# A change to a kernel

A Trainium2 kernel in Tile. Each change is traced through the code before it is run; then its result is given, and at the end why.

## The inputs

From the reference program:

~~~python
D_MODEL = 1024
BATCH = 1
SEQ = 512
DEPTH = 1
CHUNK = 64
N_MEM = 256
N_MIXERS = 3
MIXER_W = D_MODEL
GDN_DK = 128
GDN_DV = 128
GDN_HEADS = MIXER_W // GDN_DV
GDN_KW = GDN_HEADS * GDN_DK
GDN_VW = GDN_HEADS * GDN_DV
GDN_QKV = 2 * GDN_KW + GDN_VW
CONV_K = 4
ML_DQK = 64
ML_DV = 128
ML_HEADS = MIXER_W // ML_DV
ML_KW = ML_HEADS * ML_DQK
ML_VW = ML_HEADS * ML_DV
SB_DH = 64
SB_HEADS = MIXER_W // SB_DH
SB_W = SB_HEADS * SB_DH
SB_BLOCK = 128
MEM_HEADS = 4
MEM_DH = 128
MEM_W = MEM_HEADS * MEM_DH
MIX_W = MIXER_W + MEM_W
GDN_IN = GDN_QKV + GDN_VW + 2 * GDN_HEADS + MEM_W
ML_IN = 2 * ML_KW + 2 * ML_VW + 2 * ML_HEADS + MEM_W
SB_IN = 3 * SB_W + MEM_W
D_FF = -(-8 * D_MODEL // (3 * 256)) * 256
N_GDN = (DEPTH + 2) // N_MIXERS
N_ML = (DEPTH + 1) // N_MIXERS
N_SB = DEPTH // N_MIXERS
EPS = 1e-6
DEPTH_2 = 2
N_HEADS = 16
N_KV_GROUPS = 2
HEADS_PER_GROUP = N_HEADS // N_KV_GROUPS
HEAD_DIM = 64
N_KV_PARTS = 6
N_BRANCH = 3
L_CMP = 32
STRIDE_CMP = 16
L_SLC = 64
def setup_inputs(seed=0):
    out = dict(first_inputs(seed))
    for name, value in second_inputs(seed + 1).items():
        if name != "x":
            out[name + "_2"] = value
    return out
def setup_inputs(seed=0):
    import zlib
    import numpy as np
    out = dict(_drawn_inputs(seed))
    spreads = {}
    factors = {'mem_norm': 8.0,
     'norm_post_mix': 3.124,
     'norm_pre_ffn': 2.921,
     'norm_post_ffn': 4.241,
     'gdn_out_norm': 3.266,
     'a_norm_2': 2.773,
     'a_pw1_b_2': 6.736,
     'a_dw_b_2': 3.74,
     'a_ln_b_2': 7.18,
     'a_pw2_b_2': 4.327,
     'kv_norm_2': 4.971,
     'cmp_pos_k_2': 8.0,
     'cmp_pos_v_2': 3.985,
     'b_norm_2': 8.0}
    for name, (base, spread) in spreads.items():
        noise = np.random.default_rng([zlib.crc32(name.encode()), seed]).standard_normal(out[name].shape)
        drawn = base * np.exp(spread * noise) if base else spread * noise
        out[name] = __import__('jax').numpy.asarray(drawn.astype(out[name].dtype))
    for name, factor in factors.items():
        out[name] = (out[name] * factor).astype(out[name].dtype)
    return out
~~~

## The kernel

This version passes the check below. Parts that the changes do not touch are left out, as marked.

~~~python
from contextlib import ExitStack
import numpy as np
import concourse.bass as bass
import concourse.tile as tile
from concourse import mybir
from concourse._compat import with_exitstack
F32 = mybir.dt.float32
F32R = mybir.dt.float32r
BF16 = mybir.dt.bfloat16
AF = mybir.ActivationFunctionType
ALU = mybir.AluOpType
AX = mybir.AxisListType
PSUM = bass.MemoryType.PSUM
P = 128
S = 512
D = 1024
KD = D // P
FF = 2816
KF = FF // P
NH = 8
NB = S // P
EPS = 1e-6
NEG = -1e30
NQH = 16
CMP = 31
C_ID, C_TRI, C_DM, C_LV = 0, 128, 256, 512
C_SL, C_POS, C_CPOS, C_CM, C_VA, C_CAUS = 1408, 1424, 1936, 1968, 2096, 2100
C_M16, C_I16 = 2228, 2356
C_ALL = 2372
def constants():
# ... lines 31 to 40 left out
    hi = (sl.view(np.uint32) & np.uint32(0xFFFFF000)).view(np.float32)
    lo = sl - hi
    for h in range(NQH):
        r = 64 if h % 2 == 0 else 0
        c[r, C_SL + h] = hi[h]
        c[r + 1, C_SL + h] = lo[h]
    c[:, C_POS:C_POS + S] = np.arange(S) - 256
    c[:, C_CPOS:C_CPOS + 32] = 16 * np.arange(32) + 31 - 256
    for qb in range(NB):
        ok = (16 * np.arange(32)[None, :] + 31 <= qb * P + row) & (np.arange(32)[None, :] < CMP)
        c[:, C_CM + 32 * qb:C_CM + 32 * (qb + 1)] = np.where(ok, 0.0, NEG)
        c[:, C_VA + qb] = qb * P + i >= 31
    c[:, C_CAUS:C_CAUS + P] = np.where(col > row, NEG, 0.0)
# ... lines 54 to 68 stand in the diff
    psg = ctx.enter_context(tc.tile_pool(name="psg", bufs=4, space=PSUM))
    pso = ctx.enter_context(tc.tile_pool(name="pso", bufs=1, space=PSUM))
    def slot(name, dt=F32):
        return act.tile([P, S], dt, tag="s", name=name)
    def bank(name):
        return psg.tile([P, S], F32, tag="g", name=name)
    def small(name, w, tag="sm"):
        one = tag in ("vr", "cpr", "w2", "cht", "ch", "ckt", "cp2")
        return (sm1 if one else sm).tile([P, w], F32, tag=f"{tag}{w}", name=name)
    V, A, T, G = nc.vector, nc.scalar, nc.tensor, nc.gpsimd
    cst = const.tile([P, 256], F32, name="cst")
    nc.scalar.dma_start(out=cst, in_=I["cst"][:, 0:256])
    ident, triu = cst[:, 0:P], cst[:, P:2 * P]
# ... lines 82 to 88 left out
        ps = bank(f"p_{name}")
# ... lines 90 to 93 left out
    def split(name, src, scale=None):
        hi, lo = slot(name + "h", F32R), slot(name + "l", F32R)
        if scale is None:
            A.copy(hi, src)
            V.tensor_tensor(lo, src, hi.bitcast(F32), ALU.subtract)
        else:
            A.activation(hi, src, AF.Copy, scale=scale)
            V.scalar_tensor_tensor(lo, src, scale, hi.bitcast(F32), ALU.mult, ALU.subtract)
        return hi, lo
    def weights(name, W, k0, nk, c0, w, pad=None):
        raw = wraw.tile([P, 1024], F32, tag="raw", name=f"{name}_r")
        hi = whi.tile([P, 1024], F32R, tag="hi", name=f"{name}_h")
        lo = wlo.tile([P, 1024], F32R, tag="lo", name=f"{name}_l")
        n = nk * (pad or w)
        raw, hi, lo = (t[:, 0:n].rearrange("p (k c) -> p k c", k=nk) for t in (raw, hi, lo))
        if pad:
            V.memset(raw[:, :, w:pad], 0.0)
        nc.sync.dma_start(out=raw[:, :, 0:w],
                          in_=W[k0 * P:(k0 + nk) * P, c0:c0 + w].rearrange("(k p) c -> p k c", p=P))
        A.copy(hi, raw)
        V.tensor_tensor(lo, raw, hi.bitcast(F32), ALU.subtract)
        return hi, lo
    def prod(ps, wh, wl, x, first, last):
        xh, xl = x
        T.matmul(ps, wh, xh, start=first, stop=False)
        T.matmul(ps, wh, xl, start=False, stop=False)
        T.matmul(ps, wl, xh, start=False, stop=last)
    def ksplit(kt, cnt):
# ... lines 122 to 156 stand in the diff
                V.tensor_tensor(self.acc, self.acc, sq, ALU.add)
        def rstd(self, n=D):
            ps = bank(self.name + "p")
            T.matmul(ps, ones, self.acc, start=True, stop=True)
            t = slot(self.name + "t")
            A.activation(t, ps, AF.Sqrt, bias=epst, scale=1.0 / n)
# ... lines 163 to 168 stand in the diff
        for b in range(nb):
            ss = small(f"{name}ss{b}", 2, "xss")
            tt = []
            for hf in range(2):
                t = slot(f"{name}{b}_{hf}")
                eng.dma_start(out=t, in_=src[b * P:(b + 1) * P, hf * S:(hf + 1) * S])
                s2 = slot(f"{name}q{b}_{hf}")
                A.activation(s2, t, AF.Square, accum_out=ss[:, hf:hf + 1])
                tt.append(t)
            rm = small(f"{name}r{b}", 1, "xr")
            V.tensor_tensor(rm, ss[:, 0:1], ss[:, 1:2], ALU.add)
            A.activation(rm, rm, AF.Sqrt, bias=epst, scale=1.0 / D)
            V.reciprocal(rm, rm)
            for t in tt:
                V.tensor_scalar(t, t, rm, None, ALU.mult)
            res.append(tt)
        return res
    xn = rows_normed("x", I["x"], NB, nc.sync)
    xs = []
    for c in range(KD):
        ps = bank(f"xt{c}")
# ... lines 190 to 199 stand in the diff
    abn = const.tile([P, NB, 2, NH], F32, name="abn")
    A.copy(abn.rearrange("p a b c -> p (a b c)"), ps[:, 0:64])
    dtb = const.tile([P, 2, NH], F32, name="dtb")
    nc.gpsimd.dma_start(out=dtb[:, 0, :], in_=I["gdn_dt_bias"].partition_broadcast(P))
    nc.gpsimd.dma_start(out=dtb[:, 1, :], in_=I["gdn_a_log"].partition_broadcast(P))
    V.tensor_tensor(abn[:, :, 0, :], abn[:, :, 0, :], dtb[:, 0, :].unsqueeze(1).to_broadcast([P, NB, NH]), ALU.add)
# ... lines 206 to 209 left out
    l1p = const.tile([P, NB, 2, NH], F32, name="l1p")
    A.activation(l1p.rearrange("p a b c -> p (a b c)"), mag, AF.Ln, bias=1.0)
    gd = const.tile([P, NB, NH], F32, name="gd")
    V.scalar_tensor_tensor(gd, abn[:, :, 0, :], 0.0, l1p[:, :, 0, :], ALU.max, ALU.add)
    lb = const.tile([P, NB, NH], F32, name="lb")
    V.scalar_tensor_tensor(lb, abn[:, :, 1, :], 0.0, l1p[:, :, 1, :], ALU.min, ALU.subtract)
    beta = const.tile([P, NB, NH], F32, name="beta")
    A.activation(beta, lb, AF.Exp)
    A.activation(dtb[:, 1, :], dtb[:, 1, :], AF.Exp)
    V.scalar_tensor_tensor(gd, gd, -1.0, dtb[:, 1, :].unsqueeze(1).to_broadcast([P, NB, NH]), ALU.mult, ALU.mult)
    ps = bank("Gp")
    T.matmul(ps[:, 0:32], triu, gd.rearrange("p a b -> p (a b)"), start=True, stop=True)
    T.matmul(ps[:, 32:64], ones, gd.rearrange("p a b -> p (a b)"), start=True, stop=True)
    Gc = const.tile([P, 2, NB, NH], F32, name="Gc")
    A.copy(Gc.rearrange("p x a b -> p (x a b)"), ps[:, 0:64])
    gl = const.tile([P, NB, NH], F32, name="gl")
    A.activation(gl, Gc[:, 1], AF.Exp)
    dump("G", Gc.rearrange("p x a b -> p (x a b)"))
# ... lines 228 to 230 left out
    nc.gpsimd.dma_start(out=dm.rearrange("p a b -> p (a b)"), in_=I["cst"][:, C_DM:C_DM + 256])
    lv = const.tile([P, 2, P], F32, name="lv")
    nc.gpsimd.dma_start(out=lv.rearrange("p a b -> p (a b)"), in_=I["cst"][:, C_LV + 4 * P:C_LV + 6 * P])
    m16 = const.tile([P, P], F32, name="m16")
    nc.gpsimd.dma_start(out=m16, in_=I["cst"][:, C_M16:C_M16 + P])
    i16 = const.tile([P, 16], F32, name="i16")
    nc.gpsimd.dma_start(out=i16, in_=I["cst"][:, C_I16:C_I16 + 16])
    def v4(t):
        return t.rearrange("p (c i) -> p c i", i=P)
    def bl(t, c):
# ... lines 241 to 249 stand in the diff
                if nm != "z":
                    A.activation(t, ps, AF.Copy, scale=cvw[3][:, ct:ct + 1])
                    for d in (1, 2, 3):
                        V.scalar_tensor_tensor(t[:, d:], ps[:, 0:S - d], cvw[3 - d][:, ct:ct + 1], t[:, d:],
                                               ALU.mult, ALU.add)
                A.activation(t, ps if nm == "z" else t, AF.Silu)
# ... lines 256 to 262 stand in the diff
        for i, (nm, t) in enumerate((("k", kT), ("q", qT), ("v", vT))):
            ps = bank(f"nat{nm}{h}")
            for c in range(NB):
                T.transpose(bl(ps, c), bl(t, c), ident)
            nat[nm] = ps
            if nm != "v":
                s2 = slot(f"sq{nm}{h}")
                A.activation(s2, ps, AF.Square)
                V.tensor_reduce(ss[:, 4 * i:4 * i + 4], v4(s2), AX.X, ALU.add)
# ... lines 272 to 277 stand in the diff
        cs = sm.tile([P, 5, NB], F32, tag="cs", name=f"cs{h}")
        bj, aL, aP, ea, ek = (cs[:, i, :] for i in range(5))
        V.tensor_tensor(bj, Gc[:, 0, :, h], lr[:, 0:4], ALU.subtract)
        V.tensor_tensor(aL, lb[:, :, h], lr[:, 0:4], ALU.add)
        V.tensor_tensor(aL, aL, Gc[:, 0, :, h], ALU.add)
        V.scalar_tensor_tensor(aP, lr[:, 4:8], -0.5 * float(np.log(128.0)), Gc[:, 0, :, h], ALU.add, ALU.add)
        V.tensor_tensor(ek, Gc[:, 1, :, h], bj, ALU.subtract)
# ... lines 285 to 288 left out
        V.tensor_tensor(v4(kg), v4(nat["k"]), cbc(ek), ALU.mult)
        mats = []
        for i, (nm, col, mv) in enumerate((("L", aL, kT), ("P", aP, qT))):
            pb = bank(f"pb{nm}{h}")
            for c in range(NB):
                T.transpose(bl(pb, c), col[:, c:c + 1].to_broadcast([P, P]), ident)
            dd = slot(f"dd{nm}{h}")
            for c in range(NB):
                V.scalar_tensor_tensor(bl(dd, c), bl(pb, c), bj[:, c:c + 1], dm[:, i, :], ALU.subtract, ALU.add)
            A.activation(dd, dd, AF.Exp)
            if i == 1:
                eq = slot(f"eq{h}")
                A.activation(eq, pb, AF.Exp)
                V.tensor_tensor(eq, eq, qT, ALU.mult)
            pk = bank(f"pk{nm}{h}")
            for c in range(NB):
# ... lines 305 to 314 stand in the diff
        V.tensor_copy(xc, i16.unsqueeze(1).to_broadcast([P, NB, 16]))
        for i in range(15, 0, -1):
            w = 16 - i
            br = sm.tile([P, NB, 16], F32, tag="br", name=f"br{h}_{i}")
# ... lines 319 to 329 stand in the diff
            py = bank(f"py{h}_{l}")
            for c in range(NB):
# ... lines 332 to 360 stand in the diff
            pc = bank(f"pc{h}_{c}")
            if Sst is not None:
# ... lines 363 to 373 stand in the diff
            if c < NB - 1:
                T.matmul(pc[:, 2 * P:3 * P], bl(kg, c), vn, start=True, stop=True)
                Sn = small(f"S{h}_{c}", P, "S")
                if Sst is None:
                    V.tensor_copy(Sn, pc[:, 2 * P:3 * P])
# ... lines 379 to 387 stand in the diff
        A.activation(rs, rs, AF.Exp, scale=-0.5)
# ... lines 389 to 446 stand in the diff
                T.matmul(ps[:, 256 * i:256 * (i + 1)], bl(qm[h], 2 * qp + i), mkh, start=True, stop=True)
            nm = small(f"mnm{h}_{qp}", 2, "mnm")
            V.tensor_reduce(nm, ps.rearrange("p (a b) -> p a b", b=256), AX.X, ALU.max)
            V.tensor_scalar(nm, nm, -sc, None, ALU.mult)
            p = slot(f"mp{h}_{qp}")
            den = small(f"mden{h}_{qp}", 2, "mden")
            for i in range(2):
                A.activation(p[:, 256 * i:256 * (i + 1)], ps[:, 256 * i:256 * (i + 1)], AF.Exp,
                             bias=nm[:, i:i + 1], scale=sc, accum_out=den[:, i:i + 1])
            V.reciprocal(den, den)
# ... lines 457 to 473 stand in the diff
            t = slot(f"{name}v{m}")
# ... lines 475 to 481 stand in the diff
            V.scalar_tensor_tensor(yv[m], yv[m], g[:, m:m + 1], r, ALU.mult, ALU.mult)
            V.tensor_tensor(yv[m], yv[m], h_old[m], ALU.add)
            nx.append(split(f"{name}x{m}", yv[m], g_next[:, m:m + 1]))
            sn.add(yv[m])
        return yv, nx, sn.rstd()
    def plain_add(name, W, xin, h_old, g_next, bias=None, extra=None):
        hn, nx, sn = [], [], Sq(name + "n")
        nx2 = []
        def ev(m, ps):
            t = slot(f"{name}v{m}")
            if bias is None:
                V.tensor_tensor(t, ps, h_old[m], ALU.add)
            else:
                V.scalar_tensor_tensor(t, ps, bias[:, m:m + 1], h_old[m], ALU.add, ALU.add)
            hn.append(t)
# ... lines 497 to 503 stand in the diff
        def ev(m, ps):
            j, i = divmod(m, 4)
            if i < 2:
                t = slot(f"{name}g{m}")
                V.tensor_tensor(t, ps, r, ALU.mult)
                A.activation(t, t, AF.Silu)
                gate[i] = t
            else:
                t = gate[i - 2]
# ... lines 513 to 537 stand in the diff
    for m in range(KD):
        dump(f"h1_{m}", hT[m])
    hid = ffn_in("f1", I["w_ffn_in"], xs, r)
    g_po = colvec(I["norm_post_ffn"], KD, "g_po")
    g_a = colvec(I["a_norm_2"], KD, "g_a")
    hT, xs, r = normed_add("f2", I["w_ffn_out"], hid, g_po, hT, g_a)
    for m in range(KD):
        dump(f"h2_{m}", hT[m])
    b1 = colvec(I["a_pw1_b_2"], 16, "b1")
    dwb = colvec(I["a_dw_b_2"], KD, "dwb")
    lng, lnb = colvec(I["a_ln_g_2"], KD, "lng"), colvec(I["a_ln_b_2"], KD, "lnb")
# ... lines 549 to 556 stand in the diff
        T.transpose(ps[:, 0:31], (dwr if c < 4 else dwr2)[0:31, (c % 4) * P:(c % 4 + 1) * P], ident[0:31, 0:31])
        A.copy(dww[:, c, 0:31], ps[:, 0:31])
    sig, cv = {}, []
    sums = {}
    def ev_pw1(m, ps):
# ... lines 562 to 570 left out
        V.scalar_tensor_tensor(t, t, b1[:, c:c + 1], sig[c], ALU.add, ALU.mult)
        acc = slot(f"dw{c}")
        V.tensor_scalar(acc, t, dww[:, c, 30:31], dwb[:, c:c + 1], ALU.mult, ALU.add)
        for d in range(1, 31):
            V.scalar_tensor_tensor(acc[:, d:], t[:, 0:S - d], dww[:, c, 30 - d:31 - d], acc[:, d:], ALU.mult, ALU.add)
        if c == 0:
            ps = bank("lnk")
            T.matmul(ps, ones, acc, start=True, stop=True)
            k = slot("lnk")
            A.activation(k, ps, AF.Copy, scale=1.0 / P)
            sums["k"] = k
        V.tensor_tensor(acc, acc, sums["k"], ALU.subtract)
        cv.append(acc)
        if c == 0:
            sums["s"] = slot("lns")
            V.tensor_copy(sums["s"], acc)
            sums["q"] = Sq("lnq")
# ... lines 588 to 597 stand in the diff
    A.activation(mu, ps, AF.Copy, scale=1.0 / D)
    mu2 = slot("mu2")
    A.activation(mu2, mu, AF.Square)
    ps = bank("lnv")
    T.matmul(ps, ones, sums["q"].acc, start=True, stop=True)
    V.scalar_tensor_tensor(mu2, ps, 1.0 / D, mu2, ALU.mult, ALU.subtract)
    A.activation(mu2, mu2, AF.Sqrt, bias=epst)
    rl = slot("rl")
    V.reciprocal(rl, mu2)
    xs = []
    for c in range(KD):
        V.tensor_tensor(cv[c], cv[c], mu, ALU.subtract)
        V.scalar_tensor_tensor(cv[c], cv[c], lng[:, c:c + 1], rl, ALU.mult, ALU.mult)
        A.activation(cv[c], cv[c], AF.Silu, bias=lnb[:, c:c + 1])
        xs.append(split(f"lx{c}", cv[c]))
    g_f0 = colvec(I["ffn_norm_2"][0], KD, "g_f0")
    hT, xs, sn = plain_add("p2", I["a_pw2_w_2"], xs, hT, g_f0, bias=b2)
    for m in range(KD):
        dump(f"h3_{m}", hT[m])
    hid = ffn_in("f3", I["ffn_w_in_2"][0], xs, sn.rstd())
    g_kv = colvec(I["kv_norm_2"], KD, "g_kv")
    hT, xs, sn = plain_add("f4", I["ffn_w_out_2"][0], hid, hT, g_kv)
    r = sn.rstd()
    for m in range(KD):
        dump(f"h4_{m}", hT[m])
    kv = []
    def ev_kv(m, ps):
# ... lines 625 to 635 stand in the diff
    nc.gpsimd.dma_start(out=cmsk.rearrange("p a b -> p (a b)"), in_=I["cst"][:, C_CM:C_CM + 128])
    va = const.tile([P, NB], F32, name="va")
    nc.gpsimd.dma_start(out=va, in_=I["cst"][:, C_VA:C_VA + NB])
    slp = const.tile([P, NQH], F32, name="slp")
    nc.gpsimd.dma_start(out=slp, in_=I["cst"][:, C_SL:C_SL + NQH])
    caus = const.tile([P, P], F32, name="caus")
    nc.gpsimd.dma_start(out=caus, in_=I["cst"][:, C_CAUS:C_CAUS + P])
# ... lines 643 to 645 left out
    V.tensor_copy(identb, ident)
    def keys(name, kf, g, pos, mk_tile):
        gs = slice(64 * g, 64 * g + 64)
        k1, ke, ko = (mk_tile(f"{name}{x}") for x in ("1", "e", "o"))
        n = kf.shape[-1]
        A.copy(k1[0:64, 0:n], kf[gs])
        A.copy(k1[64:128, 0:n], kf[gs])
        kh = k1[gs, 0:n].bitcast(F32)
        V.tensor_tensor(ke[0:64, 0:n], kf[gs], kh, ALU.subtract)
        V.tensor_tensor(ko[64:128, 0:n], kf[gs], kh, ALU.subtract)
        A.copy(ke[64:128, :], pos[64:128, :])
        A.copy(ko[0:64, :], pos[0:64, :])
        return k1, (ke, ko)
    K, VN = {}, {}
    for br, (mk_, mv_) in enumerate(((2, 3), (4, 5))):
        for g in range(2):
            K[br, g] = keys(f"K{br}{g}", kv[mk_], g, posr, lambda n: slot(n, F32R))
        ps = bank(f"vn{br}")
        for c in range(NB):
            T.transpose(bl(ps, c), bl(kv[mv_], c), ident)
        VN[br] = slot(f"vN{br}")
        V.tensor_copy(VN[br], ps)
    hid_ps = bank("cmh")
    for i, (raw, pos, w1) in enumerate(((kv[0], I["cmp_pos_k_2"], I["phi_k_w1_2"]),
                                        (kv[1], I["cmp_pos_v_2"], I["phi_v_w1_2"]))):
        pr = small(f"cpr{i}", P, "cpr")
        nc.gpsimd.dma_start(out=pr[0:16, :], in_=pos.rearrange("(a b) d -> a (b d)", b=2))
        ps = bank(f"cpp{i}")
        T.transpose(ps[:, 0:16], pr[0:16, :], ident[0:16, 0:16])
        p2 = small(f"cp2{i}", 16, "cp2")
# ... lines 676 to 683 stand in the diff
            A.copy(r2[0:64, :], raw[gs])
            A.copy(r2[64:128, 0:S - 1], raw[gs, 1:S])
            wn = slot(f"wn_{i}{g}")
            wv = wn.rearrange("p (l n) -> p l n", n=32)
            for j in range(2):
                src = r2[:, 16 * j:16 * j + 496].rearrange("p (n l w) -> p l n w", l=8, w=2)[:, :, :, 0]
                V.tensor_tensor(wv[:, 8 * j:8 * j + 8, 0:CMP], src,
                                p2[:, 8 * j:8 * j + 8].unsqueeze(2).to_broadcast([P, 8, CMP]), ALU.add)
            o = hid_ps[0:CMP, (2 * i + g) * 64:(2 * i + g + 1) * 64]
            for l in range(16):
                T.matmul(o, wv[:, l, 0:CMP], w1s[l // 8][:, (l % 8) * 64:(l % 8 + 1) * 64],
# ... lines 695 to 700 left out
    ps = bank("cht")
    for j in range(4):
        T.transpose(ps[0:64, 32 * j:32 * j + CMP], ch[0:CMP, 64 * j:64 * j + 64], ident[0:CMP, 0:CMP])
# ... lines 704 to 707 left out
    ps = bank("ckt")
# ... lines 709 to 713 left out
    ps = bank("cvn")
    for g in range(2):
        T.matmul(ps[0:32, 64 * g:64 * g + 64], cht[0:64, 64 + 32 * g:96 + 32 * g], w2[0:64, 64:128],
                 start=True, stop=True)
    VC = const.tile([P, 2, 2, P], F32, name="VC")
    V.memset(VC, 0.0)
    for g in range(2):
# ... lines 721 to 730 stand in the diff
        T.transpose(ps[:, 48 * c:48 * c + 48], gt[0:48, c * P:(c + 1) * P], ident[0:48, 0:48])
    gate = const.tile([P, NB, 3, NQH], F32, name="gate")
    A.copy(gate.rearrange("p a b c -> p (a b c)"), ps[:, 0:192])
    V.tensor_tensor(gate[:, :, 0, :], gate[:, :, 0, :], va.unsqueeze(2).to_broadcast([P, NB, NQH]), ALU.mult)
    Q = {}
    def ev_q(m, ps):
        qf = slot(f"qf{m}")
        V.scalar_tensor_tensor(qf, ps, 0.125, r, ALU.mult, ALU.mult)
        for i in range(2):
            h = 2 * m + i
            a, b = (slice(0, 64), slice(64, 128))[::1 if i == 0 else -1]
            q1, q2 = slot(f"Q1_{h}", F32R), slot(f"Q2_{h}", F32R)
            A.copy(q1[a], qf[a])
            V.tensor_tensor(q1[b], qf[a], q1[a].bitcast(F32), ALU.subtract)
            A.copy(q2[a], qf[a])
            V.tensor_scalar(q2[b], posr[b], 0.0, slp[b, h:h + 1], ALU.mult, ALU.add)
            Q[h] = q1, q2
    yo = []
    def scores(ps, h, kk, qb, n, mask, msl):
# ... lines 750 to 753 left out
        T.matmul(msl, identb, mask, start=False, stop=False)
# ... lines 755 to 757 left out
    def attend4(h0):
        g = h0 // 8
        ps = bank(f"cs{h0}")
# ... lines 761 to 777 left out
        ps = bank(f"cpT{h0}")
        for qb in range(NB):
# ... lines 780 to 782 left out
        for hp in range(2):
            po = pso.tile([P, S], F32, tag="o", name=f"ao{h0}_{hp}")
# ... lines 785 to 788 left out
    def attend(h, g, po, half):
        pp = {}
        for qb in range(NB):
            n = (qb + 1) * P
            nm, den = small(f"nm{h}_{qb}", 2, "nm"), small(f"dn{h}_{qb}", 2, "dn")
            for br in range(2):
# ... lines 795 to 798 left out
                A.activation(p[:, 0:n], ps[:, 0:n], AF.Exp, bias=nm[:, br:br + 1], accum_out=den[:, br:br + 1])
                pp[qb, br] = p
            V.reciprocal(den, den)
            V.tensor_tensor(den, den, gate[:, qb, 1:3, h], ALU.mult)
            for br in range(2):
                V.tensor_scalar(pp[qb, br][:, 0:n], pp[qb, br][:, 0:n], den[:, br:br + 1], None, ALU.mult)
        plan = [[(0, 0)], [(0, 1), (0, 3)], [(0, 2), (1, 2)], [(1, 0)], [(1, 1), (1, 3)]]
        mm = []
        for i, parts in enumerate(plan):
            ps = bank(f"pT{h}_{i}")
            off = 0
            t = slot(f"pt{h}_{i}")
            for br, kb in parts:
                for qb in range(kb, NB):
                    T.transpose(ps[:, off + (qb - kb) * P:off + (qb - kb + 1) * P], bl(pp[qb, br], kb), ident)
                w = (NB - kb) * P
                mm.append((br, kb, t[:, off:off + w]))
                off += w
            (A.copy if i % 2 else V.tensor_copy)(t, ps)
        for j, (br, kb, rhs) in enumerate(mm):
# ... lines 819 to 825 stand in the diff
    g_f1 = colvec(I["ffn_norm_2"][1], KD, "g_f1")
    hT, xs, sn = plain_add("bo", I["b_w_out_2"], yo, hT, g_f1)
    for m in range(KD):
        dump(f"h5_{m}", hT[m])
    hid = ffn_in("f5", I["ffn_w_in_2"][1], xs, sn.rstd())
    hT, xs, sn = plain_add("f6", I["ffn_w_out_2"][1], hid, hT, None)
    g_fin = colvec(I["final_norm_2"], KD, "g_fin")
    ps = bank("fin")
    for b in range(NB):
        T.matmul(ps[:, 2 * b:2 * b + 2], bl(sn.acc, b), ones[:, 0:2], start=True, stop=True)
    rf = small("rf", 8, "rf")
    A.activation(rf, ps[:, 0:8], AF.Sqrt, bias=epst, scale=1.0 / D)
    V.reciprocal(rf, rf)
    for m in range(KD):
        V.tensor_scalar(hT[m], hT[m], g_fin[:, m:m + 1], None, ALU.mult)
    for b in range(NB):
        for hf in range(2):
            ps = bank(f"ot{b}_{hf}")
# ... lines 844 to 881 left out
~~~

## The check

Each version is built for the chip and then run in the instruction-level simulator with its race detector on. The run must end, and the outputs must be finite and agree with the reference within bounds. A version can fail by a data race, a semaphore race, a deadlock, NaN or inf, wrong values, a read of memory that it has not written, or a refusal by the build. The simulator fills memory that was never written with NaN and refuses most reads of bytes that still belong to an earlier tile. Tile gives a tile its slot at its first write; tiles of one tag take their slots in the order in which the code first writes them, while other ready work may be reordered; a deadlock over slots is found when the kernel is built.

## Change 1, to the kernel above

~~~diff
--- before.py
+++ after.py
@@ -54,15 +54,44 @@
     c[:, C_M16:C_M16 + P] = row // 16 == col // 16
     c[:, C_I16:C_I16 + 16] = row % 16 == np.arange(16)[None, :]
     return c
+class Mix:
+    def __init__(self):
+        self.clock, self.streams = 0.0, []
+    def add(self, gen, rank):
+        self.streams.append([rank, len(self.streams), gen, self.clock, None])
+    def step(self):
+        live = sorted(self.streams, key=lambda t: t[:2])
+        ok = [t for t in live if t[4] is None or t[4]()]
+        if not ok:
+            raise RuntimeError("all streams wait")
+        now = [t for t in ok if t[3] <= self.clock + 1e-9]
+        if not now:
+            self.clock = min(t[3] for t in ok)
+            return
+        t = now[0]
+        try:
+            got = next(t[2])
+        except StopIteration:
+            self.streams.remove(t)
+            return
+        if callable(got):
+            t[4] = got
+            return
+        t[4] = None
+        self.clock += got[0]
+        t[3] = self.clock + got[1]
+    def run(self):
+        while self.streams:
+            self.step()
 @with_exitstack
 def body(ctx, tc, I, out, dump=None):
     nc = tc.nc
     dump = dump or (lambda *a: None)
     const = ctx.enter_context(tc.tile_pool(name="const", bufs=1))
-    act = ctx.enter_context(tc.tile_pool(name="act", bufs=66))
+    act = ctx.enter_context(tc.tile_pool(name="act", bufs=63))
     wraw = ctx.enter_context(tc.tile_pool(name="wraw", bufs=4))
-    whi = ctx.enter_context(tc.tile_pool(name="whi", bufs=3))
-    wlo = ctx.enter_context(tc.tile_pool(name="wlo", bufs=3))
+    whi = ctx.enter_context(tc.tile_pool(name="whi", bufs=4))
+    wlo = ctx.enter_context(tc.tile_pool(name="wlo", bufs=4))
     sm = ctx.enter_context(tc.tile_pool(name="sm", bufs=4))
     sm1 = ctx.enter_context(tc.tile_pool(name="sm1", bufs=1))
     psm = ctx.enter_context(tc.tile_pool(name="psm", bufs=3, space=PSUM))
@@ -122,35 +151,54 @@
         n = -(-kt * cnt // 8)
         a = [kt // n + (i < kt % n) for i in range(n)]
         return [(sum(a[:i]), a[i]) for i in range(n)]
-    def dense(name, W, xs, groups, evac, n=S):
+    def pairs(c0, n):
+        return [(c0 + 256 * i, 2) for i in range(n // 2)] + ([(c0 + 128 * (n - 1), 1)] if n % 2 else [])
+    plan, loaded, place = [], {}, {}
+    AHEAD = 2
+    def planned(name, W, kt, groups, pad=None, w=None):
+        place[name] = len(plan)
+        for c0, cnt in groups:
+            for k0, nk in ksplit(kt, cnt):
+                plan.append((f"{name}_{c0}_{k0}", W, k0, nk, c0, w or cnt * P, pad))
+    def unit(i):
+        for j in range(i, min(i + 1 + AHEAD, len(plan))):
+            if j not in loaded:
+                loaded[j] = weights(*plan[j])
+        return loaded[i]
+    def dense_g(name, xs, groups, evac, n=S):
         kt = len(xs)
-        m = 0
+        m, u = 0, place[name]
         for c0, cnt in groups:
             pss = [psm.tile([P, S], F32, tag="m", name=f"{name}{m + j}") for j in range(cnt)]
             for k0, nk in ksplit(kt, cnt):
-                wh, wl = weights(f"{name}{m}_{k0}", W, k0, nk, c0, cnt * P)
+                wh, wl = unit(u)
+                u += 1
                 for j in range(cnt):
                     for k in range(nk):
                         cs = slice(j * P, (j + 1) * P)
                         prod(pss[j][:, 0:n], wh[:, k, cs], wl[:, k, cs], xs[k0 + k],
                              k0 + k == 0, k0 + k == kt - 1)
-            for j in range(cnt):
-                evac(m + j, pss[j][:, 0:n])
+                        if k0 + k == kt - 1:
+                            evac(m + j, pss[j][:, 0:n])
+                        yield 0.65 * n / S, 0.0
             m += cnt
-    def dense_narrow(name, W, xs, c0, w, pad):
+    def narrow_g(name, xs, pad, evac):
         ps = psm.tile([P, S], F32, tag="m", name=name)
-        wh, wl = weights(name, W, 0, KD, c0, w, pad)
+        wh, wl = unit(place[name])
         for k in range(KD):
             prod(ps[0:pad, :], wh[:, k, 0:pad], wl[:, k, 0:pad], xs[k], k == 0, k == KD - 1)
-        return ps[0:pad, :]
-    def pairs(c0, n):
-        return [(c0 + 256 * i, 2) for i in range(n // 2)] + ([(c0 + 128 * (n - 1), 1)] if n % 2 else [])
+        evac(ps[0:pad, :])
+        yield 5.2, 0.0
+    def dense(*a, **k):
+        for _ in dense_g(*a, **k):
+            pass
+    late = {}
     class Sq:
         def __init__(self, name):
             self.name, self.acc = name, None
         def add(self, src):
             sq = slot(self.name + "q")
-            A.activation(sq, src, AF.Square)
+            late[self.name[0:2]] = A.activation(sq, src, AF.Square).ins
             if self.acc is None:
                 self.acc = sq
             else:
@@ -163,6 +211,33 @@
             r = slot(self.name + "r")
             V.reciprocal(r, t)
             return r
+    def ffn_groups():
+        return sum([[(256 * j, 2), (FF + 256 * j, 2)] for j in range(KF // 2)], [])
+    W, Wb = I["gdn_w_in"], I["b_w_in_2"]
+    planned("ab", W, KD, [(4096, 1)], pad=32, w=16)
+    for h in range(NH):
+        for nm, ct in (("k", 8 + h), ("q", h), ("v", 16 + h), ("z", 24 + h)):
+            planned(f"w{nm}{h}", W, KD, [(ct * P, 1)])
+    planned("wqm", W, KD, pairs(4112, 4))
+    planned("wmk", I["w_mem_kv"], KD, pairs(0, 4))
+    place["wmv"] = len(plan)
+    for k0 in range(0, KD, 2):
+        plan.append((f"wmv{k0}", I["w_mem_kv"], k0, 2, S, S, None))
+    planned("wo", I["w_out"], 12, pairs(0, KD))
+    planned("f1", I["w_ffn_in"], KD, ffn_groups())
+    planned("f2", I["w_ffn_out"], KF, pairs(0, KD))
+    pw1_groups = sum([[(D + c * P, 1), (c * P, 1)] for c in range(KD)], [])
+    planned("p1", I["a_pw1_w_2"], KD, pw1_groups)
+    planned("p2", I["a_pw2_w_2"], KD, pairs(0, KD))
+    planned("f3", I["ffn_w_in_2"][0], KD, ffn_groups())
+    planned("f4", I["ffn_w_out_2"][0], KF, pairs(0, KD))
+    planned("kv", I["w_kv_2"], KD, pairs(0, 6))
+    planned("gate", Wb, KD, [(D, 1)], pad=64, w=48)
+    for m in range(KD):
+        planned(f"q{m}", Wb, KD, [(m * P, 1)])
+    planned("bo", I["b_w_out_2"], KD, pairs(0, KD))
+    planned("f5", I["ffn_w_in_2"][1], KD, ffn_groups())
+    planned("f6", I["ffn_w_out_2"][1], KF, pairs(0, KD))
     g_pre = colvec(I["norm_pre_mix"], KD, "g_pre")
     def rows_normed(name, src, nb, eng):
         res = []
@@ -190,10 +265,9 @@
         for b in range(NB):
             T.transpose(ps[:, b * P:(b + 1) * P], xn[b][c // 4][:, (c % 4) * P:(c % 4 + 1) * P], ident)
         xs.append(split(f"u0_{c}", ps, g_pre[:, c:c + 1]))
-    W = I["gdn_w_in"]
-    ps = dense_narrow("ab", W, xs, 4096, 16, 32)
     ab = slot("ab")
-    V.tensor_copy(ab[0:32, :], ps)
+    for _ in narrow_g("ab", xs, 32, lambda ps: V.tensor_copy(ab[0:32, :], ps)):
+        pass
     ps = bank("abp")
     for c in range(NB):
         T.transpose(ps[:, 16 * c:16 * (c + 1)], ab[0:16, c * P:(c + 1) * P], ident[0:16, 0:16])
@@ -241,9 +315,11 @@
         return t[:, c * P:(c + 1) * P]
     def cbc(col):
         return col.unsqueeze(2).to_broadcast([P, NB, P])
-    ys = []
-    def gdn_head(h):
-        kqv = {}
+    marks = {}
+    heads = [{} for _ in range(NH)]
+    ys = [None] * 12
+    def gdn_proj(h):
+        kqv = heads[h]
         def evac(nm, ct):
             def f(_, ps):
                 t = slot(f"{nm}{h}")
@@ -256,7 +332,11 @@
                 kqv[nm] = t
             return f
         for nm, ct in (("k", 8 + h), ("q", h), ("v", 16 + h), ("z", 24 + h)):
-            dense(f"w{nm}{h}", W, xs, [(ct * P, 1)], evac(nm, ct))
+            yield from dense_g(f"w{nm}{h}", xs, [(ct * P, 1)], evac(nm, ct))
+    def gdn_head(h):
+        kqv = heads[h]
+        yield lambda: "z" in kqv
+        yield 0.0, 4.0
         kT, qT, vT, zT = (kqv[n] for n in "kqvz")
         ss = small(f"ss{h}", 8, "ss")
         nat = {}
@@ -272,6 +352,8 @@
             else:
                 bv = slot(f"bv{h}")
                 V.tensor_tensor(v4(bv), v4(ps), cbc(beta[:, :, h]), ALU.mult)
+            yield 0.43, 0.0
+        yield 0.0, 3.0
         lr = small(f"lr{h}", 8, "lr")
         A.activation(lr, ss, AF.Ln, bias=epst)
         V.tensor_scalar(lr, lr, -0.5, None, ALU.mult)
@@ -305,10 +387,11 @@
                 T.matmul(bl(pk, c), bl(kT, c), bl(mv, c), start=True, stop=True)
             V.tensor_tensor(dd, dd, pk, ALU.mult)
             mats.append(dd)
+            yield 1.3, 0.0
         U, PT = mats
         um = slot(f"um{h}")
         mask = lambda m: m.unsqueeze(1).to_broadcast([P, NB, P])
-        G.tensor_tensor(v4(um), v4(U), mask(m16), ALU.mult)
+        marks[h] = G.tensor_tensor(v4(um), v4(U), mask(m16), ALU.mult).ins
         uc = sm.tile([P, NB, 16], F32, tag="uc", name=f"uc{h}")
         V.tensor_reduce(uc, um.rearrange("p (c b i) -> p c i b", b=8, i=16), AX.X, ALU.add)
         xc = sm.tile([P, NB, 16], F32, tag="xc", name=f"xc{h}")
@@ -319,11 +402,13 @@
             V.stream_shuffle(br[:, :, 0:w], xc[:, :, i:16], [i] * 16 + [16 + i] * 16)
             V.tensor_tensor(br[:, :, 0:w], br[:, :, 0:w], uc[:, :, i:i + 1].to_broadcast([P, NB, w]), ALU.mult)
             V.tensor_tensor(xc[:, :, i:16], xc[:, :, i:16], br[:, :, 0:w], ALU.subtract)
+            yield 0.0, 0.7 + (2.0 if i == 15 else 0.0)
         XT, X = slot(f"XT{h}"), slot(f"X{h}")
         e4 = lambda t: t.rearrange("p (c b i) -> p c b i", b=8, i=16)
         G.tensor_tensor(e4(XT), xc.unsqueeze(2).to_broadcast([P, NB, 8, 16]),
                         m16.rearrange("p (b i) -> p b i", i=16).unsqueeze(1).to_broadcast([P, NB, 8, 16]), ALU.mult)
         V.transpose(X, XT)
+        yield 0.0, 2.2
         for l in range(2):
             u = slot(f"u{h}_{l}")
             G.tensor_tensor(v4(u), v4(U), mask(lv[:, l, :]), ALU.mult)
@@ -332,29 +417,34 @@
                 T.matmul(bl(py, c), bl(u, c), bl(X, c), start=True, stop=True)
             y = slot(f"y{h}_{l}")
             A.copy(y, py)
+            yield 0.87, 1.0
             pz = bank(f"pz{h}_{l}")
             for c in range(NB):
                 T.matmul(bl(pz, c), bl(XT, c), bl(y, c), start=True, stop=True)
             V.tensor_tensor(X, X, pz, ALU.subtract)
             if l == 0:
                 V.transpose(XT, X)
+                yield 0.87, 1.6
             else:
                 pt = bank(f"pt{h}_{l}")
                 for c in range(NB):
                     T.matmul(bl(pt, c), bl(y, c), bl(XT, c), start=True, stop=True)
                 V.tensor_tensor(XT, XT, pt, ALU.subtract)
+                yield 1.74, 1.0
         py = bank(f"py{h}_2")
         for c in range(NB):
             T.matmul(py[64:128, 64 * c:64 * c + 64], U[0:64, c * P + 64:(c + 1) * P], X[0:64, c * P:c * P + 64],
                      start=True, stop=True)
         y = slot(f"y{h}_2")
         A.copy(y[64:128, 0:256], py[64:128, 0:256])
+        yield 0.45, 0.8
         pt = bank(f"pt{h}_2")
         for c in range(NB):
             T.matmul(pt[0:64, 64 * c:64 * c + 64], y[64:128, 64 * c:64 * c + 64], XT[64:128, c * P + 64:(c + 1) * P],
                      start=True, stop=True)
         V.tensor_scalar(v4(XT)[0:64, :, 64:128], pt[0:64, 0:256].rearrange("p (c i) -> p c i", c=NB), -1.0, None,
                         ALU.mult)
+        yield 0.45, 0.8
         po = pso.tile([P, S], F32, tag="o", name=f"po{h}")
         Sst = None
         for c in range(NB):
@@ -363,11 +453,13 @@
                 T.matmul(pc[:, 0:P], bl(kT, c), Sst, start=True, stop=True)
                 r = small(f"rr{h}_{c}", P, "rr")
                 V.scalar_tensor_tensor(r, pc[:, 0:P], ea[:, c:c + 1], bl(bv, c), ALU.mult, ALU.add)
+                yield 0.22, 0.7
             else:
                 r = bl(bv, c)
             T.matmul(pc[:, P:2 * P], bl(XT, c), r, start=True, stop=True)
             vn = small(f"vn{h}_{c}", P, "vn")
             A.copy(vn, pc[:, P:2 * P])
+            yield 0.22, 0.6
             if Sst is not None:
                 T.matmul(bl(po, c), Sst, bl(eq, c), start=True, stop=False)
             T.matmul(bl(po, c), vn, bl(PT, c), start=Sst is None, stop=True)
@@ -379,9 +471,11 @@
                 else:
                     V.scalar_tensor_tensor(Sn, Sst, gl[:, c, h:h + 1], pc[:, 2 * P:3 * P], ALU.mult, ALU.add)
                 Sst = Sn
+            yield 0.65, 0.7
         osq = slot(f"osq{h}")
         A.activation(osq, po, AF.Square)
         pr = bank(f"pr{h}")
+        yield 0.0, 0.8
         T.matmul(pr, ones, osq, start=True, stop=True)
         rs = slot(f"rs{h}")
         A.activation(rs, pr, AF.Ln, bias=epst, scale=1.0 / P)
@@ -389,58 +483,61 @@
         V.scalar_tensor_tensor(rs, po, g_out, rs, ALU.mult, ALU.mult)
         V.tensor_tensor(rs, rs, zT, ALU.mult)
         dump(f"o{h}", rs)
-        ys.append(split(f"ym{h}", rs))
-    for h in range(NH):
-        gdn_head(h)
+        ys[h] = split(f"ym{h}", rs)
+        yield 0.86, 0.0
     qm = []
     def ev_qm(m, ps):
         t = slot(f"qm{m}")
         A.copy(t, ps)
         qm.append(t)
-    dense("wqm", W, xs, pairs(4112, 4), ev_qm)
     g_mem = colvec(I["mem_norm"], KD, "g_mem")
-    mn = rows_normed("mem", I["mem"], 2, nc.gpsimd)
-    ms = []
-    for c2 in range(KD // 2):
-        ps = bank(f"mt{c2}")
-        for i in range(2):
-            c = 2 * c2 + i
-            for b in range(2):
-                T.transpose(ps[:, (2 * i + b) * P:(2 * i + b + 1) * P],
-                            mn[b][c // 4][:, (c % 4) * P:(c % 4 + 1) * P], ident)
-        hi, lo = slot(f"mh{c2}", F32R), slot(f"ml{c2}", F32R)
-        for i in range(2):
-            c = 2 * c2 + i
-            w = slice(256 * i, 256 * (i + 1))
-            A.activation(hi[:, w], ps[:, w], AF.Copy, scale=g_mem[:, c:c + 1])
-            V.scalar_tensor_tensor(lo[:, w], ps[:, w], g_mem[:, c:c + 1], hi[:, w].bitcast(F32),
-                                   ALU.mult, ALU.subtract)
-            ms.append((hi[:, w], lo[:, w]))
-    mk = []
+    ms, mk, mv = [], [], []
     def ev_mk(m, ps):
         if m % 2 == 0:
             mk.append(slot(f"mk{m}"))
         w = slice(256 * (m % 2), 256 * (m % 2 + 1))
         A.copy(mk[-1][:, w], ps)
-    dense("wmk", I["w_mem_kv"], ms, pairs(0, 4), ev_mk, n=256)
-    pv2 = [psm.tile([P, S], F32, tag="m", name=f"mv{b}") for b in range(2)]
-    for k0 in range(0, KD, 2):
-        hi, lo = weights(f"wmv{k0}", I["w_mem_kv"], k0, 2, S, S)
-        for k in range(2):
-            for b in range(2):
-                mh, ml = (t[:, b * P:(b + 1) * P] for t in ms[k0 + k])
-                T.matmul(pv2[b], mh, hi[:, k, :], start=k0 + k == 0, stop=False)
-                T.matmul(pv2[b], mh, lo[:, k, :], start=False, stop=False)
-                T.matmul(pv2[b], ml, hi[:, k, :], start=False, stop=k0 + k == KD - 1)
-    mv = []
-    for b in range(2):
-        t = slot(f"mv{b}s")
-        A.copy(t, pv2[b])
-        mv.append(t)
+    def mem_proj():
+        with tc.issue_after(marks[5]):
+            mn = rows_normed("mem", I["mem"], 2, nc.gpsimd)
+        yield from dense_g("wqm", xs, pairs(4112, 4), ev_qm)
+        for c2 in range(KD // 2):
+            ps = bank(f"mt{c2}")
+            for i in range(2):
+                c = 2 * c2 + i
+                for b in range(2):
+                    T.transpose(ps[:, (2 * i + b) * P:(2 * i + b + 1) * P],
+                                mn[b][c // 4][:, (c % 4) * P:(c % 4 + 1) * P], ident)
+            hi, lo = slot(f"mh{c2}", F32R), slot(f"ml{c2}", F32R)
+            for i in range(2):
+                c = 2 * c2 + i
+                w = slice(256 * i, 256 * (i + 1))
+                A.activation(hi[:, w], ps[:, w], AF.Copy, scale=g_mem[:, c:c + 1])
+                V.scalar_tensor_tensor(lo[:, w], ps[:, w], g_mem[:, c:c + 1], hi[:, w].bitcast(F32),
+                                       ALU.mult, ALU.subtract)
+                ms.append((hi[:, w], lo[:, w]))
+            yield 0.43, 0.0
+        yield from dense_g("wmk", ms, pairs(0, 4), ev_mk, n=256)
+        pv2 = [psm.tile([P, S], F32, tag="m", name=f"mv{b}") for b in range(2)]
+        for k0 in range(0, KD, 2):
+            hi, lo = unit(place["wmv"] + k0 // 2)
+            for k in range(2):
+                for b in range(2):
+                    mh, ml = (t[:, b * P:(b + 1) * P] for t in ms[k0 + k])
+                    T.matmul(pv2[b], mh, hi[:, k, :], start=k0 + k == 0, stop=False)
+                    T.matmul(pv2[b], mh, lo[:, k, :], start=False, stop=False)
+                    T.matmul(pv2[b], ml, hi[:, k, :], start=False, stop=k0 + k == KD - 1)
+                yield 1.3, 0.0
+        for b in range(2):
+            t = slot(f"mv{b}s")
+            A.copy(t, pv2[b])
+            mv.append(t)
     sc = float(P) ** -0.5
-    for h in range(4):
+    def mem_head(h):
+        yield lambda: len(mv) == 2 and len(qm) == 4
+        yield 0.0, 1.0
         mkh = mk[h // 2][:, 256 * (h % 2):256 * (h % 2 + 1)]
-        pT = [bank(f"mpT{h}_{b}") for b in range(2)]
+        pp = []
         for qp in range(2):
             ps = bank(f"mss{h}_{qp}")
             for i in range(2):
@@ -457,17 +554,53 @@
             for i in range(2):
                 V.tensor_scalar(p[:, 256 * i:256 * (i + 1)], p[:, 256 * i:256 * (i + 1)], den[:, i:i + 1], None,
                                 ALU.mult)
-                for b in range(2):
-                    T.transpose(bl(pT[b], 2 * qp + i), p[:, 256 * i + P * b:256 * i + P * (b + 1)], ident)
+            pp.append(p)
+            yield 0.87, 0.0
+        yield 0.0, 2.5
         pts = []
         for b in range(2):
+            pT = bank(f"mpT{h}_{b}")
+            for qb in range(NB):
+                T.transpose(bl(pT, qb), pp[qb // 2][:, 256 * (qb % 2) + P * b:256 * (qb % 2) + P * (b + 1)], ident)
             t = slot(f"mpt{h}_{b}")
-            (A.copy if b else V.tensor_copy)(t, pT[b])
+            (A.copy if b else V.tensor_copy)(t, pT)
             pts.append(t)
+        yield 0.87, 0.8
         po = pso.tile([P, S], F32, tag="o", name=f"mo{h}")
         for b in range(2):
             T.matmul(po, bl(mv[b], h), pts[b], start=b == 0, stop=b == 1)
-        ys.append(split(f"yq{h}", po))
+        ys[8 + h] = split(f"yq{h}", po)
+        yield 1.72, 0.0
+    hT, xr = [], []
+    def residual():
+        yield lambda: len(mv) == 2
+        with tc.issue_after(marks[7]):
+            for b in range(NB):
+                for hf in range(2):
+                    t = slot(f"xr{b}_{hf}")
+                    nc.gpsimd.dma_start(out=t, in_=I["x"][b * P:(b + 1) * P, hf * S:(hf + 1) * S])
+                    xr.append(t)
+        for c in range(KD):
+            ps = bank(f"xt2{c}")
+            for b in range(NB):
+                T.transpose(bl(ps, b), bl(xr[2 * b + c // 4], c % 4), ident)
+            t = slot(f"h0_{c}")
+            A.copy(t, ps)
+            hT.append(t)
+            yield 0.43, 0.5
+    def projections():
+        for h in range(NH):
+            yield lambda h=h: h < 3 or ys[h - 3] is not None
+            yield from gdn_proj(h)
+        yield from mem_proj()
+    mix = Mix()
+    for h in range(NH):
+        mix.add(gdn_head(h), h)
+    for h in range(4):
+        mix.add(mem_head(h), 20 + h)
+    mix.add(residual(), 30)
+    mix.add(projections(), 40)
+    mix.run()
     def normed_add(name, W, xin, g, h_old, g_next):
         yv, sy = [], Sq(name + "y")
         def ev(m, ps):
@@ -475,7 +608,7 @@
             V.tensor_copy(t, ps)
             yv.append(t)
             sy.add(ps)
-        dense(name, W, xin, pairs(0, KD), ev)
+        dense(name, xin, pairs(0, KD), ev)
         r = sy.rstd()
         hn, nx, sn = [], [], Sq(name + "n")
         for m in range(KD):
@@ -497,7 +630,7 @@
             if g_next is not None:
                 nx.append(split(f"{name}x{m}", t, g_next[:, m:m + 1]))
             sn.add(t)
-        dense(name, W, xin, pairs(0, KD), ev)
+        dense(name, xin, pairs(0, KD), ev)
         return hn, nx, sn
     def ffn_in(name, W, xin, r):
         gate, hid = {}, []
@@ -513,25 +646,8 @@
                 V.tensor_tensor(t, t, ps, ALU.mult)
                 V.tensor_tensor(t, t, r, ALU.mult)
                 hid.append(split(f"{name}s{m}", t))
-        groups = []
-        for j in range(KF // 2):
-            groups += [(256 * j, 2), (FF + 256 * j, 2)]
-        dense(name, W, xin, groups, ev)
+        dense(name, xin, ffn_groups(), ev)
         return hid
-    hT = []
-    for b in range(NB):
-        for hf in range(2):
-            t = slot(f"xr{b}_{hf}")
-            nc.gpsimd.dma_start(out=t, in_=I["x"][b * P:(b + 1) * P, hf * S:(hf + 1) * S])
-            hT.append(t)
-    xr, hT = hT, []
-    for c in range(KD):
-        ps = bank(f"xt2{c}")
-        for b in range(NB):
-            T.transpose(bl(ps, b), bl(xr[2 * b + c // 4], c % 4), ident)
-        t = slot(f"h0_{c}")
-        A.copy(t, ps)
-        hT.append(t)
     g_pm = colvec(I["norm_post_mix"], KD, "g_pm")
     g_pf = colvec(I["norm_pre_ffn"], KD, "g_pf")
     hT, xs, r = normed_add("wo", I["w_out"], ys, g_pm, hT, g_pf)
@@ -549,8 +665,9 @@
     b2 = colvec(I["a_pw2_b_2"], KD, "b2")
     dwr = slot("dwr")
     dwr2 = slot("dwr2")
-    nc.gpsimd.dma_start(out=dwr[0:31, :], in_=I["a_dw_w_2"][:, 0:S])
-    nc.gpsimd.dma_start(out=dwr2[0:31, :], in_=I["a_dw_w_2"][:, S:2 * S])
+    with tc.issue_after(late["f2"]):
+        nc.scalar.dma_start(out=dwr[0:31, :], in_=I["a_dw_w_2"][:, 0:S])
+        nc.scalar.dma_start(out=dwr2[0:31, :], in_=I["a_dw_w_2"][:, S:2 * S])
     dww = const.tile([P, KD, 32], F32, name="dww")
     for c in range(KD):
         ps = bank(f"dwp{c}")
@@ -588,10 +705,7 @@
         else:
             V.tensor_tensor(sums["s"], sums["s"], acc, ALU.add)
         sums["q"].add(acc)
-    groups = []
-    for c in range(KD):
-        groups += [(D + c * P, 1), (c * P, 1)]
-    dense("p1", I["a_pw1_w_2"], xs, groups, ev_pw1)
+    dense("p1", xs, pw1_groups, ev_pw1)
     ps = bank("lnm")
     T.matmul(ps, ones, sums["s"], start=True, stop=True)
     mu = slot("mu")
@@ -625,11 +739,12 @@
         t = slot(f"kv{m}")
         V.tensor_tensor(t, ps, r, ALU.mult)
         kv.append(t)
-    dense("kv", I["w_kv_2"], xs, pairs(0, 6), ev_kv)
+    dense("kv", xs, pairs(0, 6), ev_kv)
     g_b = colvec(I["b_norm_2"], KD, "g_b")
     xs = [split(f"bx{m}", hT[m], g_b[:, m:m + 1]) for m in range(KD)]
     posr = slot("posr")
-    nc.gpsimd.dma_start(out=posr, in_=I["cst"][:, C_POS:C_POS + S])
+    with tc.issue_after(late["f4"]):
+        nc.scalar.dma_start(out=posr, in_=I["cst"][:, C_POS:C_POS + S])
     cpos = const.tile([P, 32], F32, name="cpos")
     nc.gpsimd.dma_start(out=cpos, in_=I["cst"][:, C_CPOS:C_CPOS + 32])
     cmsk = const.tile([P, NB, 32], F32, name="cmsk")
@@ -676,8 +791,9 @@
         A.copy(p2, ps[:, 0:16])
         w1s = [slot(f"w1_{i}_{j}") for j in range(2)]
         for j in range(2):
-            nc.gpsimd.dma_start(out=w1s[j].rearrange("p (a f) -> p a f", f=64),
-                                in_=w1[j * 1024:(j + 1) * 1024, :].rearrange("(a p) f -> p a f", p=P))
+            with tc.issue_after(late["f4"]):
+              nc.scalar.dma_start(out=w1s[j].rearrange("p (a f) -> p a f", f=64),
+                                  in_=w1[j * 1024:(j + 1) * 1024, :].rearrange("(a p) f -> p a f", p=P))
         for g in range(2):
             gs = slice(64 * g, 64 * g + 64)
             r2 = slot(f"r2_{i}{g}")
@@ -721,10 +837,9 @@
         for hh in range(4):
             V.tensor_copy(VC[32 * hh:32 * hh + 32, g, hh // 2, 64 * (hh % 2):64 * (hh % 2) + 64],
                           ps[0:32, 64 * g:64 * g + 64])
-    Wb = I["b_w_in_2"]
-    ps = dense_narrow("gate", Wb, xs, D, 48, 64)
     gt = slot("gt")
-    V.tensor_tensor(gt[0:64, :], ps, r[0:64, :], ALU.mult)
+    for _ in narrow_g("gate", xs, 64, lambda ps: V.tensor_tensor(gt[0:64, :], ps, r[0:64, :], ALU.mult)):
+        pass
     A.activation(gt[0:64, :], gt[0:64, :], AF.Sigmoid)
     ps = bank("gtp")
     for c in range(NB):
@@ -819,7 +934,8 @@
             T.matmul(po[64 * half:64 * half + 64, kb * P:S], VN[br][:, kb * P + 64 * g:kb * P + 64 * g + 64], rhs,
                      start=False, stop=j == len(mm) - 1)
     for m4 in range(4):
-        dense(f"q{m4}", Wb, xs, pairs(m4 * 256, 2), lambda m, ps, m4=m4: ev_q(2 * m4 + m, ps))
+        for m in (2 * m4, 2 * m4 + 1):
+            dense(f"q{m}", xs, [(m * P, 1)], lambda _, ps, m=m: ev_q(m, ps))
         attend4(4 * m4)
     for m in range(KD):
         dump(f"yo_{m}", yo[m][0].bitcast(F32))
~~~

### Trace

**Step 1. The hunks in order.**
- A `Mix` class is added. `act` (tag "s") goes from 66 to 63 slots, and `whi` and `wlo` go from 3 to 4.
- `dense` becomes the generator `dense_g`, fed by `plan`/`unit` with `AHEAD = 2`. `narrow_g` and `late` are added.
- `planned(...)` lists every weight load.
- `gdn_proj`, `gdn_head`, `mem_proj`, `mem_head` and `residual` become streams. They touch tags "g", "m", "o" and "s".
- `normed_add`, `plain_add` and `ffn_in` call `dense` without `W`, and the residual block moves.
- Some DMAs move to `nc.scalar` under `issue_after(late[...])`.
- The gate and Q projections use single-column groups.

**Step 2. Weight plan order.** Is each unit used at the index where it was planned? The plan runs ab, k/q/v/z per head, wqm, wmk, wmv, wo, f1, f2, p1, p2, f3, f4, kv, gate, q0..q7, bo, f5, f6. The code consumes them in that order. `planned` and `dense_g` both use `ksplit(kt, cnt)`: for ab `ksplit(8,1)` is one unit, for wo kt=12 matches `ys = [None] * 12`, and for f2 kt=22 matches 22 hidden tiles. At use of unit i, units i, i+1 and i+2 are held. Four buffers cover that, since `range(i, min(i + 1 + AHEAD, len(plan)))` stops at i+2.

**Step 3. Names.** `attend` binds its own local `plan`, so the outer list is untouched. The key `late["f2"]` comes from `Sq(name + "y")` and `Sq(name + "n")` with `self.name[0:2]`, and normed_add f2 precedes its use. `late["f4"]` is set by plain_add f4 before `posr`. Both marks are ACT instructions, and the DMAs placed behind them issue from ACT.

**Step 4. `marks[5]` and `marks[7]`.** Could a key be missing? Head 5 needs about 11 units from its "z" to its mark (4.0, 3 × 0.43, 3.0, 2 × 1.3). Projections 6 and 7 take 20.8 each before `mem_proj`, and heads rank ahead of projections. Head 7 likewise marks during the 20.8 of wqm, before `len(mv) == 2`. Both keys exist.

**Step 5. `pso`, one buffer, across streams.** A head holds `po` from chunk 0 to `rs`, about 12 units. The next head lags by at least 20.8, and the earlier head ranks higher. For mem_head 0 against head 7, a hand count puts head 7's last `po` read roughly 2 units before mem_head 0's first write. The margin is thin, but that estimate does not show an overlap.

**Step 6. Slots of tag "s" in the mixed phase.** Near the end of the head projections: `xs` 16, `ys` about 12, a late head about 7 (kT, zT, bv, kg, eq, PT, XT), a mid head about 11, mem rows 4, qm 4. That is about 54, under 63. The residual stage comes after the last use of `xs`, so it stays near the same level.

**Step 7. Slots of tag "s" in `ffn_in`.** The pool shrank; does the feed-forward still fit? Take f1. Held throughout:
- `hT`, 8 tiles, because `normed_add` later reads `h_old[m]`;
- `xs`, 8 splits of hi and lo, 16 tiles, because every output column reads every `xs[k]`;
- `r`, 1 tile.

The sum is 25. Each hidden column adds 2 through `split`, whose tiles come from `slot` and so carry tag "s", and they live until f2. `ffn_groups()` gives 11 trips j of two gate columns and two up columns, so 22 hidden columns need 44 slots.

First trip, j=0: gate tiles make 27. For each up column, `V.tensor_tensor(t, t, ps, ALU.mult)` works in place, then `split` takes 2 and the gate tile goes. The trip ends at 29. Middle trip, j=5: it starts at 25+20 = 45 and ends at 49. Trip j=9 starts at 25+36 = 61, and its two gate tiles make 63.

**Step 8. Trip j=9 with 63 slots.** The pool is now full. The first up column's `split` needs a slot for hi and one for lo, while its source `t` is still read by the subtraction. None is free. Which of the 63 can go?
- The 36 hidden tiles wait for f2, which needs all 22 columns.
- `hT` waits for f2's additions.
- `r` is read by the trip j=10 columns.
- The two gate tiles wait for their own splits.
- `xs` is released only after the last matmul of j=10.

**Step 9. Can j=10's matmuls run ahead and release `xs`?** The in-place multiplies of j=9 free its two PSUM tiles without a slot. Trip j=10 needs four tiles of tag "m": two gates, two ups. `psm` has `bufs=3`. A gate tile is evacuated only into a new slot, by `t = slot(f"{name}g{m}")` and `V.tensor_tensor(t, ps, r, ALU.mult)`, and no slot is free. So the two gates and one up fill the three banks, and the last up column never gets one. `xs` is never released. The cycle is closed: split waits for a slot, the slot for `xs`, `xs` for the last up matmul, that matmul for a bank, and the bank for a gate slot.

**Step 10. Cross-check with 66 slots.** Does the same count reject the passing code? Trip j=9: 63, then 65, release to 64, then 66, release to 65. Trip j=10: the first gate takes slot 66 and frees its bank. The second gate holds one bank, and both up columns run in the other two, so `xs` is released. It closes exactly at 66. The count therefore agrees with the old constant, and 63 falls short by three. The per-column evacuation in `dense_g` removes no live tile here.

**Step 11. Remaining places.** The `nc.scalar` DMAs are plain float copies, legal on that queue. `whi` and `wlo` grow by 8 KiB together and `act` gives back 6 KiB. The constant and small pools are partly left out, so the space total cannot be formed.

**Step 12. Weighing.** The slot cycle in `ffn_in` f1 depends on no schedule, because no reordering yields a fourth "m" bank or a free slot. The thin `po` margin of step 5 is only possible and is of the same kind. The forecast is a slot deadlock, found when the kernel is built.

Verdict before the run: it deadlocks (chance of passing: 5 in 100).

### Result

The version deadlocked.

~~~text
DeadlockException: Deadlock detected!
Tile cpr1_11039 (needed by I-11040, InstDMACopy from kernel.py::787) is waiting for a slot of tag 'cpr128' of pool 'sm1' (bufs=1); all of that tag's slots are held by cpr0_10985.
Tile r_dwb_7060 (needed by I-7061, InstDMACopy from kernel.py::117) is waiting for a slot of tag 'vr128' of pool 'sm1' (bufs=1); all of that tag's slots are held by r_b1_7054.
Tile f1s38h_6076 (needed by I-6078, InstTensorCopy from kernel.py::126) is waiting for a slot of tag 's' of pool 'act' (bufs=63); all of that tag's slots are held by f1g36_6006, f1g37_6021, f1s10h_5082, f1s10l_5083, f1s11h_5100, f1s11l_5101, f1s14h_5224, f1s14l_5225, f1s15h_5242, f1s15l_5243, f1s18h_5366, f1s18l_5367, f1s19h_5384, f1s19l_5385, f1s22h_5508, f1s22l_5509, f1s23h_5526, f1s23l_5527, f1s26h_5650, f1s26l_5651, f1s27h_5668, f1s27l_5669, f1s2h_4798, f1s2l_4799, f1s30h_5792, f1s30l_5793, f1s31h_5810, f1s31l_5811, f1s34h_5934, f1s34l_5935, f1s35h_5952, f1s35l_5953, f1s3h_4816, f1s3l_4817 [cut]
Tile f2_0_8_h_6255 (needed by I-6258, InstTensorCopy from kernel.py::142) is waiting for a slot of tag 'hi' of pool 'whi' (bufs=4); all of that tag's slots are held by f1_5376_0_h_6101, f1_5376_4_h_6131, f2_0_0_h_6169, f2_0_4_h_6199.
Tile f143_6167 (needed by I-6186, InstMatmult from kernel.py::147) is waiting for a slot of tag 'm' of pool 'psm' (bufs=3); all of that tag's slots are held by f140_6098, f141_6099, f142_6166.
Tile f2_256_0_r_6374 (needed by I-6377, InstDMACopy from kernel.py::140) is waiting for a slot of tag 'raw' of pool 'wraw' (bufs=4); all of that tag's slots are held by f2_0_12_r_6284, f2_0_16_r_6314, f2_0_19_r_6344, f2_0_8_r_6254.
If the tiles on a line above must be live at the same time, raise bufs= for their tag or give some of them another tag.
  line 994, in kernel: with tile.TileContext(nc) as tc:
~~~

## Trying a fix

Steps 7 to 9 found this. f1s38h waits in the line for tag "s" (bufs=63), whose visible holders include f1g36 and f1g37; that list is cut. f143 waits in the line for "m", held by f140, f141 and f142. The trigger is act at 63; 66 is needed, within the old space.

~~~diff
--- before.py
+++ after.py
@@ -89,6 +89,6 @@
     dump = dump or (lambda *a: None)
     const = ctx.enter_context(tc.tile_pool(name="const", bufs=1))
-    act = ctx.enter_context(tc.tile_pool(name="act", bufs=63))
-    wraw = ctx.enter_context(tc.tile_pool(name="wraw", bufs=4))
+    act = ctx.enter_context(tc.tile_pool(name="act", bufs=66))
+    wraw = ctx.enter_context(tc.tile_pool(name="wraw", bufs=2))
     whi = ctx.enter_context(tc.tile_pool(name="whi", bufs=4))
     wlo = ctx.enter_context(tc.tile_pool(name="wlo", bufs=4))
~~~

With 66 slots trip j=9 ends at 65, gate f1g40 takes the last, and both up columns run in the remaining banks, so xs is released. Two raw buffers return 8 KiB, which pays for the larger whi and wlo, so these four pools total what they did before the change. A raw tile is freed by its own split, before the matmuls. Left-out uses of wraw and faults behind f1 remain the risk. Chance of passing: 82 in 100.

The patched version passed the check.

The run confirms that 66 slots break the cycle and that the weight plan works with two raw buffers; the patched version was not run on a chip. The patch cures the fault for the check. It gives up the smaller `act` and leaves room for two raw weight loads instead of four. Untested alternative: `wraw` at 4 with `whi` and `wlo` at 3, the three units that step 2 counts.

## Why change 1 failed

The deciding rule comes from the check's description and the code: a tile gets its slot at its first write, and tiles of one tag that are live at once may not exceed `bufs`. Before the change, the same `split` and the same `bufs=3` in `psm` were protected by 66 slots, which let one gate of the last trip be evacuated, so that all matmuls reading `xs` could run.

On a chip. The build stops while the instructions are being ordered, so no program exists and nothing reaches a chip.

The trace in hindsight. Steps 7 to 9 decided it, and their counts hold against the message. Step 10's bound of 66 also recounts, and the patched version passes with exactly that many.

Step 6 was an estimate; the message settles it, since the build got through the mixed phase with 63 slots. Step 5 rested on a hand-estimated margin for `po`. The patched version has the same `Mix` order and the same one-buffer `pso`, and it passed, so the doubt does not end in a deadlock there. Step 1 says too much of `planned(...)`: the four `wmv` loads are put into `plan` by `plan.append`, and the `w1s` tiles are loaded outside the plan. The deadlock does not turn on this. Step 11 left the space total open. The message shows no refusal for space, and the patched version gives `act`, `wraw`, `whi` and `wlo` together what they had before the change.

To carry over. When a change lowers the `bufs` of a shared tag, recount the peak of live tiles in every later phase that uses the tag, here the feed-forward with `hT`, `xs` and the growing hidden splits. Then check whether the PSUM buffers let the matmuls that would free the inputs finish.
